# A change to a kernel

A Trainium2 kernel in Tile. Each change is traced through the code before it is run; then its result is given, and at the end why.

## The inputs

From the reference program:

~~~python
D_MODEL = 1024
BATCH = 1
SEQ = 512
DEPTH = 1
D_FF = 2816
MLSTM_HEADS = 4
MLSTM_DQK = 128
MLSTM_DV = 256
MLSTM_CHUNK = 64
CONV_WIDTH = 4
FOX_HEADS = 16
FOX_DH = 64
FOX_BLOCK = 128
N_MOD = 9
EPS = 1e-6
MLSTM_QK = MLSTM_HEADS * MLSTM_DQK
MLSTM_V = MLSTM_HEADS * MLSTM_DV
FOX_W = FOX_HEADS * FOX_DH
MIX_SPLITS = (MLSTM_QK, MLSTM_QK, MLSTM_V, MLSTM_V, MLSTM_HEADS, MLSTM_HEADS, FOX_W, FOX_W, FOX_W, FOX_HEADS, D_MODEL, D_MODEL)
MIX_WIDTH = 2 * MLSTM_QK + 2 * MLSTM_V + 2 * MLSTM_HEADS + 3 * FOX_W + FOX_HEADS + 2 * D_MODEL
kernel_name = "hybrid_mlstm_fox_macaron_adaln"
_drawn_inputs = setup_inputs
def setup_inputs(seed: int = 0) -> dict:
    key = jax.random.key(seed)
    ks = jax.random.split(key, 24)
    f32 = jnp.float32
    L = DEPTH
    D = D_MODEL
    def nrm(k, shape, scale):
        return jax.random.normal(k, shape, f32) * scale
    def gain(k, shape):
        return 1.0 + 0.05 * jax.random.normal(k, shape, f32)
    offs = _mix_offsets()
    b_mix = nrm(ks[9], (L, MIX_WIDTH), 0.02)
    b_mix = b_mix.at[:, offs[5]:offs[6]].add(jnp.linspace(3.0, 6.0, MLSTM_HEADS))
    b_mix = b_mix.at[:, offs[9]:offs[10]].add(jnp.linspace(2.0, 7.0, FOX_HEADS))
    return {
        "x": nrm(ks[0], (BATCH, SEQ, D), 1.0),
        "c": nrm(ks[1], (BATCH, D), 1.0),
        "w_ada": nrm(ks[2], (L, D, N_MOD * D), 0.5 * D ** -0.5),
        "b_ada": nrm(ks[3], (L, N_MOD * D), 0.02),
        "ffn1_norm_g": gain(ks[4], (L, D)),
        "ffn1_w_in": nrm(ks[5], (L, D, 2 * D_FF), D ** -0.5),
        "ffn1_w_out": nrm(ks[6], (L, D_FF, D), D_FF ** -0.5),
        "mix_norm_g": gain(ks[7], (L, D)),
        "w_mix": nrm(ks[8], (L, D, MIX_WIDTH), D ** -0.5),
        "b_mix": b_mix,
        "conv_w": nrm(ks[10], (L, CONV_WIDTH, 2 * MLSTM_QK), CONV_WIDTH ** -0.5),
        "conv_b": nrm(ks[11], (L, 2 * MLSTM_QK), 0.02),
        "mlstm_norm_g": gain(ks[12], (L, MLSTM_HEADS, MLSTM_DV)),
        "fox_q_norm_g": gain(ks[13], (L, FOX_HEADS, FOX_DH)),
        "fox_k_norm_g": gain(ks[14], (L, FOX_HEADS, FOX_DH)),
        "w_branch_a": nrm(ks[15], (L, MLSTM_V, D), MLSTM_V ** -0.5),
        "w_branch_b": nrm(ks[16], (L, FOX_W, D), FOX_W ** -0.5),
        "w_out": nrm(ks[17], (L, D, D), D ** -0.5),
        "ffn2_norm_g": gain(ks[18], (L, D)),
        "ffn2_w_in": nrm(ks[19], (L, D, 2 * D_FF), D ** -0.5),
        "ffn2_w_out": nrm(ks[20], (L, D_FF, D), D_FF ** -0.5),
    }
def setup_inputs(seed=0):
    import zlib
    import numpy as np
    out = dict(_drawn_inputs(seed))
    spreads = {}
    factors = {'b_ada': 3.69,
     'ffn1_norm_g': 7.629,
     'mix_norm_g': 8.0,
     'conv_b': 64.0,
     'mlstm_norm_g': 44.7,
     'fox_q_norm_g': 8.0,
     'fox_k_norm_g': 8.0,
     'ffn2_norm_g': 7.689,
     'conv_w': 3.448}
    for name, (base, spread) in spreads.items():
        noise = np.random.default_rng([zlib.crc32(name.encode()), seed]).standard_normal(out[name].shape)
        drawn = base * np.exp(spread * noise) if base else spread * noise
        out[name] = __import__('jax').numpy.asarray(drawn.astype(out[name].dtype))
    for name, factor in factors.items():
        out[name] = (out[name] * factor).astype(out[name].dtype)
    return out
~~~

## The kernel

This version passes the check below. Parts that the changes do not touch are left out, as marked.

~~~python
from contextlib import ExitStack
import concourse.bass as bass
from concourse import mybir
from concourse.masks import make_identity
F32 = mybir.dt.float32
F32R = mybir.dt.float32r
I32 = mybir.dt.int32
AF = mybir.ActivationFunctionType
ALU = mybir.AluOpType
AX = mybir.AxisListType
PSUM = bass.MemoryType.PSUM
DRAM = bass.MemoryType.DRAM
P = 128
T = 512
NT = 4
D = 1024
NK = 8
FF = 2816
NJ = 22
NJ0 = 3
EPS = 1e-6
BIG = 1e30
RSQ = (0.2740822732448578, 0.31394892930984497, 0.37500056624412537, 0.4999983012676239, 1.0)
QM, KM, VM, OM, IG, FG, QF, KF, VF, FFG, GA, GB = (
    0, 512, 1024, 2048, 3072, 3076, 3080, 4104, 5128, 6152, 6168, 7192)
R_N2, R_N3, R_CW, R_CB, R_QK, R_GG, R_MG, R_FQ, R_FK, R_OM = 0, 8, 16, 48, 56, 64, 80, 88, 96, 104
NROW = 112
W_OFF = (0, 512, 896, 1152)
P_OFF = (0, 128, 384, 768)
PT_OFF = (0, 768, 1152, 512)
MUL, ADD, SUB, MAX, MIN = ALU.mult, ALU.add, ALU.subtract, ALU.max, ALU.min
class Layer:
    def __init__(self, tc, es, A, out, dbg=None):
        self.tc, self.nc, self.es, self.A, self.out = tc, tc.nc, es, A, out
        self.dbg = dbg or {}
        pool = lambda name, **k: es.enter_context(tc.tile_pool(name=name, **k))
# ... lines 37 to 41 left out
        self.pg = pool("pg", bufs=4, space=PSUM)
# ... lines 43 to 45 left out
    def nm(self, s):
        self.n += 1
        return f"{s}_{self.n}"
    def tmp(self, pool, name):
        return pool.tile([P, 512], F32, name=self.nm(name), tag="t2", bufs=self.ntmp)
    def dump(self, name, ap):
        if name in self.dbg:
            self.nc.sync.dma_start(self.dbg[name], ap)
    def raw(self, shape, dmas):
        t = self.wp.tile(shape, F32, name=self.nm("raw"), tag="raw", bufs=3)
        for dst, src in dmas:
            self.nc.sync.dma_start(dst(t), src)
        return t
    def split(self, src, shape, eng=None):
        nc = self.nc
        hi = self.wp.tile(shape, F32R, name=self.nm("wh"), tag="wh", bufs=4)
        lo = self.wp.tile(shape, F32R, name=self.nm("wl"), tag="wl", bufs=4)
        nc.scalar.activation(hi, src, AF.Copy)
        (eng or nc.vector).tensor_tensor(lo, src, hi, op=SUB)
        return hi, lo
    def w_stat(self, w, c0):
        sh = [P, NK, P]
        r = self.raw(sh, [(lambda t: t, w[:, c0:c0 + P].rearrange("(k p) n -> p k n", p=P))])
        return self.split(r, sh)
    def w_mov(self, w, r0, c0):
        sh = [P, 2, 512]
        r = self.raw(sh, [(lambda t: t, w[r0:r0 + 2 * P, c0:c0 + 512].rearrange("(k p) n -> p k n", p=P))])
        return self.split(r, sh)
    def mm3(self, ps, lh, ll, rh, rl, start, stop):
        mm = self.nc.tensor.matmul
        mm(ps, lh, rh, start=start, stop=False)
        mm(ps, lh, rl, start=False, stop=False)
        mm(ps, ll, rh, start=False, stop=stop)
    def gbank(self, shape=(P, 512)):
        return self.pg.tile(list(shape), F32, name=self.nm("g"), tag="g")
    def tbank(self, shape=(P, 512)):
        return self.pt.tile(list(shape), F32, name=self.nm("t"), tag="t")
    def rsqrt(self, v, n):
        nc, sp = self.nc, self.sp
        y = sp.tile([P, n], F32, name=self.nm("rq"), tag=f"rq{n}", bufs=4)
        t = sp.tile([P, n], F32, name=self.nm("rt"), tag=f"rt{n}", bufs=2)
        d = sp.tile([P, n], F32, name=self.nm("rd"), tag=f"rd{n}", bufs=2)
        V = nc.vector
        V.tensor_scalar(y.bitcast(I32), v.bitcast(I32), 1, None, op0=ALU.logical_shift_right)
        V.tensor_scalar(y.bitcast(I32), y.bitcast(I32), -1, 0x5F3759DF, op0=MUL, op1=ADD)
        V.tensor_tensor(t, y, y, op=MUL)
# ... lines 92 to 99 left out
    def consts(self, tp):
        nc, cp, A = self.nc, self.cp, self.A
        row = lambda ap: ap.rearrange("o (r p) -> (o r) p", p=P)
        bm = A["b_mix"]
        self.rowsC = tp.tile([32, P], F32, name="rowsC")
        for r, ap in ((0, row(A["c"])), (8, row(A["ffn1_norm_g"])), (16, row(A["b_ada"][:, 0:2048]))):
            nc.scalar.dma_start(self.rowsC[r:r + ap.shape[0], :], ap)
        self.ident = cp.tile([P, P], F32, name="ident")
        make_identity(nc, self.ident)
        self.one = cp.tile([P, 1], F32, name="one")
        nc.gpsimd.memset(self.one, 1.0)
        self.rowsA = tp.tile([P, P], F32, name="rowsA")
        put = lambda r, ap: nc.gpsimd.dma_start(self.rowsA[r:r + ap.shape[0], :], ap)
        put(R_N2, row(A["mix_norm_g"]))
        put(R_N3, row(A["ffn2_norm_g"]))
# ... lines 115 to 118 left out
        put(R_MG, A["mlstm_norm_g"][0].rearrange("h (r p) -> (h r) p", p=P))
        put(R_FQ, A["fox_q_norm_g"][0].rearrange("(r h) p -> r (h p)", h=2))
        put(R_FK, A["fox_k_norm_g"][0].rearrange("(r h) p -> r (h p)", h=2))
        put(R_OM, row(bm[:, OM:OM + 1024]))
        self.gbias = cp.tile([96, 1], F32, name="gbias")
        nc.gpsimd.memset(self.gbias, 0.0)
        for r, o, n in ((0, IG, 4), (32, FG, 4), (64, FFG, 16)):
            nc.gpsimd.dma_start(self.gbias[r:r + n, :], bm[0, o:o + n].unsqueeze(1))
        warm = tp.tile([P, 1], F32, name="warm")
        nc.scalar.activation(warm, self.one, AF.Silu)
        self.oneR = cp.tile([P, 1], F32R, name="oneR")
        nc.scalar.activation(self.oneR, self.one, AF.Copy)
        self.mod_d = self.dp.tile([9, D], F32, name="mod_d")
    def cols(self):
        nc, cp = self.nc, self.cp
        b = self.tbank()
        nc.tensor.transpose(b[:, 0:32], self.rowsC, self.ident[:32, :32])
        self.colC = cp.tile([P, 32], F32, name="colC")
        nc.vector.tensor_copy(self.colC, b[:, 0:32])
        self.ccol = cp.tile([P, NK], F32, name="ccol")
        nc.scalar.activation(self.ccol, b[:, 0:NK], AF.Silu)
    def cols_rest(self):
        nc, cp = self.nc, self.cp
        b = self.tbank()
        nc.tensor.transpose(b[:, 0:NROW], self.rowsA[:NROW, :], self.ident[:NROW, :NROW])
        self.colA = cp.tile([P, NROW], F32, name="colA")
        nc.vector.tensor_copy(self.colA, b[:, 0:NROW])
    def x_tiles(self):
        self.x = [[self.xp.tile([P, 512], F32, name=self.nm("x"), tag=f"x{2 * tb + h}") for h in range(2)]
                  for tb in range(NT)]
    def x_load(self, src):
        for tb in range(NT):
            for h in range(2):
                self.nc.sync.dma_start(self.x[tb][h], src[tb * P:(tb + 1) * P, h * 512:(h + 1) * 512])
    def u_tiles(self):
        self.uh = [self.up.tile([P, T], F32R, name=self.nm("uh"), tag=f"uh{k}") for k in range(NK)]
        self.ul = [self.up.tile([P, T], F32R, name=self.nm("ul"), tag=f"ul{k}") for k in range(NK)]
    def x_sq(self, tb, h, junk):
        self.nc.scalar.activation(junk, self.x[tb][h], AF.Square, accum_out=self.ss[:, tb, h:h + 1])
    def xn_ffn(self, pool):
        t = pool.tile([P, 2, 512], F32, name=self.nm("xn"), tag="xn", bufs=2)
        return [t[:, h, :] for h in range(2)]
    def xn_start(self, pool):
        return [pool.tile([P, 512], F32, name=self.nm("xn"), tag="xs", bufs=8) for h in range(2)]
    def xn_branch(self, pool):
        return [pool.tile([P, 512], F32, name=self.nm("xn"), tag="yh", bufs=8) for h in range(2)]
    def ss_tile(self):
        self.ss = self.sp.tile([P, NT, 2], F32, name=self.nm("ss"), tag="ss", bufs=2)
    def xnorm(self, hf, pool):
        nc, sp = self.nc, self.sp
        v = sp.tile([P, 2], F32, name=self.nm("v"), tag="v", bufs=2)
        s2 = self.ss[:, 2 * hf:2 * hf + 2, :]
        nc.vector.tensor_scalar(v, s2[:, :, 0], 1.0 / D, EPS, op0=MUL, op1=ADD)
        nc.vector.scalar_tensor_tensor(v, s2[:, :, 1], 1.0 / D, v, op0=MUL, op1=ADD)
        r = self.rsqrt(v, 2)
        xn = []
        for i in range(2):
            x = self.x[2 * hf + i]
            d = self.xn_tiles(pool)
            nc.vector.tensor_scalar(d[0], x[0], r[:, i:i + 1], None, op0=MUL)
            nc.scalar.activation(d[1], x[1], AF.Copy, scale=r[:, i:i + 1])
            xn.append(d)
        return xn
    def u_from(self, ps, k, c0, w, G, sh, pool, start=False):
        nc = self.nc
        uf = self.tmp(pool, "uf")
        if start:
            nc.scalar.activation(uf[:, :w], ps, AF.Identity, scale=G, bias=sh)
        else:
            nc.vector.tensor_scalar(uf[:, :w], ps, G, sh, op0=MUL, op1=ADD)
        nc.scalar.activation(self.uh[k][:, c0:c0 + w], ps, AF.Identity, scale=G, bias=sh)
        (nc.gpsimd if k % 2 and not start else nc.vector).tensor_tensor(
            self.ul[k][:, c0:c0 + w], uf[:, :w], self.uh[k][:, c0:c0 + w], op=SUB)
    def norm_half(self, hf, pool, G, sh):
        nc = self.nc
        if hf == 0:
            self.u_tiles()
        xn = self.xnorm(hf, pool)
        for k2 in range(NK // 2):
            b = self.tbank()
            for kk in range(2):
                for i in range(2):
                    k = 2 * k2 + kk
                    nc.tensor.transpose(b[:, kk * 256 + i * P:kk * 256 + (i + 1) * P],
                                        xn[i][k // 4][:, k % 4 * P:(k % 4 + 1) * P], self.ident)
            for kk in range(2):
                k = 2 * k2 + kk
                self.u_from(b[:, kk * 256:(kk + 1) * 256], k, hf * 256, 256, G[:, k:k + 1], sh[:, k:k + 1], pool)
    def gemm_stat(self, ps, w, c0, c1, ks=range(NK)):
        wh, wl = w
        for k in ks:
            self.mm3(ps[:wh.shape[2], c0:c1], wh[:, k, :], wl[:, k, :],
                     self.uh[k][:, c0:c1], self.ul[k][:, c0:c1], k == 0, k == NK - 1)
    def ada_row(self, v, pool, bank):
        nc, A = self.nc, self.A
        acc = pool.tile([P, D], F32, name=self.nm("acc"), tag="xn", bufs=2)
        br = pool.tile([1, D], F32, name=self.nm("br"), tag="xn", bufs=2)
        for k in range(NK):
            r = self.raw([P, D], [(lambda t: t, A["w_ada"][0, k * P:(k + 1) * P, v * D:(v + 1) * D])])
            if k == 0:
                nc.sync.dma_start(br, A["b_ada"][:, v * D:(v + 1) * D])
                nc.vector.tensor_scalar(acc, r, self.ccol[:, 0:1], None, op0=MUL)
            else:
# ... lines 222 to 232 left out
    def mod_cols(self, v, gain):
        nc, sp, cp = self.nc, self.sp, self.cp
        r = sp.tile([16, P], F32, name=self.nm("mr"), tag="mr", bufs=1)
        nc.sync.dma_start(r, self.mod_d[v:v + 2, :].rearrange("v (k p) -> (v k) p", p=P))
        b = self.tbank()
        nc.tensor.transpose(b[:, 0:16], r, self.ident[:16, :16])
        sh = cp.tile([P, NK], F32, name=f"sh{v}")
        G = cp.tile([P, NK], F32, name=f"G{v}")
        nc.vector.tensor_copy(sh, b[:, 0:NK])
        nc.vector.scalar_tensor_tensor(G, b[:, NK:2 * NK], 1.0, gain, op0=ADD, op1=MUL)
        return G, sh
    def mod_bcast(self, v, half, pool):
        t = pool.tile([P, 512], F32, name=self.nm("gb"), tag="gb", bufs=1)
        self.nc.sync.dma_start(t, self.mod_d[v:v + 1, half * 512:(half + 1) * 512].to_broadcast([P, 512]))
        return t
    def ffn_h(self, ps_a, ps_b, j, c0, c1, hp, tp):
        nc = self.nc
        w = c1 - c0
        s = self.tmp(tp, "sl")
        nc.scalar.activation(s[:, :w], ps_a[:, c0:c1], AF.Silu)
        nc.vector.tensor_tensor(s[:, :w], ps_b[:, c0:c1], s[:, :w], op=MUL)
        nc.scalar.activation(self.hh[j][:, c0:c1], s[:, :w], AF.Copy)
        nc.vector.tensor_tensor(self.hl[j][:, c0:c1], s[:, :w], self.hh[j][:, c0:c1], op=SUB)
    def h_tiles(self, hp):
        self.hh = [hp.tile([P, T], F32R, name=self.nm("hh"), tag=f"hh{j}", bufs=1) for j in range(NJ)]
        self.hl = [hp.tile([P, T], F32R, name=self.nm("hl"), tag=f"hl{j}", bufs=1) for j in range(NJ)]
    def ffn_in(self, w_in, j0, hp, tp, extra=None):
        for j in range(j0, NJ):
            pa, pb = self.gbank(), self.gbank()
            self.gemm_stat(pa, self.w_stat(w_in, j * P), 0, T)
            self.gemm_stat(pb, self.w_stat(w_in, FF + j * P), 0, T)
            self.ffn_h(pa, pb, j, 0, T, hp, tp)
            if extra:
                extra(j)
    def ffn_in_halves(self, w_in, nj, hp, tp):
        wa = [self.w_stat(w_in, j * P) for j in range(nj)]
        wb = [self.w_stat(w_in, FF + j * P) for j in range(nj)]
        pp = [(self.gbank(), self.gbank()) for _ in range(nj)]
        for h in range(2):
            for j in range(nj):
                c0, c1 = h * 256, (h + 1) * 256
                self.gemm_stat(pp[j][0], wa[j], c0, c1)
                self.gemm_stat(pp[j][1], wb[j], c0, c1)
                self.ffn_h(pp[j][0], pp[j][1], j, c0, c1, hp, tp)
    def token_gemm(self, lhs, nk, w, half, done, tail=2, extra=None, last=None):
        nch = nk // 2
        bank = self.tbank if half == 0 else self.gbank
        ps = [bank() for _ in range(NT)]
        def step(tb, ch, wc):
            for k2 in range(2):
                k = 2 * ch + k2
                lh, ll = lhs(k)
                self.mm3(ps[tb], lh[:, tb * P:(tb + 1) * P], ll[:, tb * P:(tb + 1) * P],
                         wc[0][:, k2, :], wc[1][:, k2, :], k == 0, k == nk - 1)
# ... lines 287 to 293 left out
        for tb in range(NT):
# ... lines 295 to 298 left out
            done(tb, half, ps[tb])
    def residual(self, factor, v, half, tp, final=False):
        nc = self.nc
        g = self.mod_bcast(v, half, tp)
        def done(tb, half, ps):
            s = slice(half * 512, (half + 1) * 512)
            t = self.tmp(tp, "rs")
            nc.vector.scalar_tensor_tensor(t, ps, factor, g, op0=MUL, op1=MUL)
            x = self.x[tb][half]
            nc.vector.tensor_tensor(x, x, t, op=ADD)
            if not final:
                self.x_sq(tb, half, t)
            else:
                nc.sync.dma_start(self.out[0, tb * P:(tb + 1) * P, s], x)
        return done
    def start(self, st, tp):
        nc, A, sp, cp = self.nc, self.A, self.sp, self.cp
        w_in = A["ffn1_w_in"][0]
        self.x_tiles()
        self.x_load(A["x"][0])
        self.cols()
        self.ss_tile()
        for tb in range(NT):
            for h in range(2):
                j = self.tmp(tp, "sq")
                if h:
                    self.x_sq(tb, h, j)
                else:
                    x = self.x[tb][h]
                    nc.vector.tensor_tensor_reduce(out=j, in0=x, in1=x, scale=1.0, scalar=0.0, op0=MUL, op1=ADD,
                                                   accum_out=self.ss[:, tb, 0:1])
        self.u_tiles()
        acc_ps = [self.gbank() for _ in range(4)] + [self.tbank() for _ in range(2)]
        cb = self.tbank()
        accs = {}
        def mod(k):
            acc = [st.tile([P, 2, P], F32, name=self.nm("ac"), tag="ac", bufs=6) for _ in range(2)]
            for q in range(2):
                r = st.tile([P, 4, 2, P], F32, name=self.nm("ar"), tag="ar", bufs=15)
                for v in range(2):
                    nc.sync.dma_start(r[:, :, v, :], A["w_ada"][0][q * 512:(q + 1) * 512, v * D + k * P:v * D + (k + 1) * P]
                                      .rearrange("(i p) n -> p i n", p=P))
                for i in range(4):
                    a, cc = acc[i % 2], self.ccol[:, 4 * q + i:4 * q + i + 1]
                    if q == 0 and i < 2:
                        nc.vector.tensor_scalar(a, r[:, i], cc, None, op0=MUL)
                    else:
                        nc.vector.scalar_tensor_tensor(a, r[:, i], cc, a, op0=MUL, op1=ADD)
            nc.vector.tensor_tensor(acc[0], acc[0], acc[1], op=ADD)
            accs[k] = acc[0]
        def prep(k):
            for v in range(2):
                nc.tensor.matmul(cb[:, 2 * k + v:2 * k + v + 1], accs[k][:, v, :], self.one, start=True, stop=True)
            m = sp.tile([P, 2], F32, name=self.nm("m"), tag="m", bufs=4)
            nc.vector.tensor_tensor(m, cb[:, 2 * k:2 * k + 2], self.colC[:, 16:32].rearrange("p (v k) -> p k v", v=2)[:, k, :], op=ADD)
            nc.vector.scalar_tensor_tensor(m[:, 1:2], m[:, 1:2], 1.0, self.colC[:, 8 + k:9 + k], op0=ADD, op1=MUL)
            sh = [P, 2, NJ0 * P]
            wr = self.raw(sh, [(lambda t, i=i: t[:, i, :],
                                w_in[k * P:(k + 1) * P, i * FF:i * FF + NJ0 * P]) for i in range(2)])
            wh, wl = self.split(wr, sh, nc.gpsimd)
            b = self.tbank()
            for tb in range(NT):
                nc.tensor.transpose(b[:, tb * P:(tb + 1) * P], xn[tb][k // 4][:, k % 4 * P:(k % 4 + 1) * P], self.ident)
            self.u_from(b, k, 0, T, m[:, 1:2], m[:, 0:1], tp, True)
            return wh, wl
        xn = self.xnorm(0, st) + self.xnorm(1, st)
        mod(0)
        nxt = prep(0)
        mod(1)
        for k in range(NK):
            wh, wl = nxt
            if k + 2 < NK:
                mod(k + 2)
            if k + 1 < NK:
                nxt = prep(k + 1)
            for j in range(NJ0):
                for i in range(2):
                    s = slice(j * P, (j + 1) * P)
                    self.mm3(acc_ps[2 * j + i], wh[:, i, s], wl[:, i, s], self.uh[k], self.ul[k], k == 0, k == NK - 1)
        self.cols_rest()
        return acc_ps
    def gates(self, mp, yp):
        nc, A, cp = self.nc, self.A, self.cp
        w = A["w_mix"][0]
        sh = [P, NK, 96]
        r = self.wp.tile(sh, F32, name="rawg", tag="raw", bufs=3)
        nc.gpsimd.memset(r, 0.0)
        for c, o, n in ((0, IG, 4), (32, FG, 4), (64, FFG, 16)):
            nc.sync.dma_start(r[:, :, c:c + n], w[:, o:o + n].rearrange("(k p) n -> p k n", p=P))
        ps = self.gbank()
        self.gemm_stat(ps, self.split(r, sh), 0, T)
        t = lambda n, p=96: mp.tile([p, T], F32, name=n, tag=n, bufs=1)
        zf, e, l, F = t("gz"), t("ge"), t("gl"), t("gF")
        nc.vector.tensor_scalar(zf, ps[:96, :], self.gbias, None, op0=ADD)
        nc.scalar.activation(e, zf, AF.Abs)
        nc.scalar.activation(e, e, AF.Exp, scale=-1.0)
        nc.scalar.activation(l, e, AF.Ln, bias=1.0)
        nc.vector.scalar_tensor_tensor(l, zf, 0.0, l, op0=MIN, op1=SUB)
        nc.gpsimd.memset(e, 0.0)
        nc.vector.tensor_tensor_scan(F, l, e, 0.0, op0=ADD, op1=ADD)
        fs, M, gm = t("gfs", 4), t("gM", 4), t("ggm", 64)
        nc.gpsimd.memset(gm, 0.0)
        nc.scalar.activation(fs, F[32:36, :], AF.Copy)
        nc.vector.tensor_tensor(gm[0:4, :], zf[0:4, :], fs, op=SUB)
        nc.vector.tensor_tensor_scan(M, gm[0:4, :], gm[0:4, :], 0.0, op0=MAX, op1=MAX)
        nc.vector.tensor_tensor(fs, fs, M, op=ADD)
        nc.scalar.activation(gm[32:36, :], fs, AF.Exp, scale=-1.0)
        b = self.tbank()
        for tb in range(NT):
            nc.tensor.transpose(b[:, tb * 64:(tb + 1) * 64], gm[:, tb * P:(tb + 1) * P], self.ident[:64, :64])
        self.gcol = yp.tile([P, NT, 64], F32, name="gcol")
        nc.vector.tensor_copy(self.gcol, b[:, 0:256].rearrange("p (b c) -> p b c", b=NT))
        af = t("gaf", 80)
        nc.scalar.activation(af[64:80, :], F[64:80, :], AF.Copy, scale=-8.0)
        self.M_d = self.dp.tile([4, T], F32, name="M_d")
        self.A_d = self.dp.tile([16, T], F32, name="A_d")
        nc.sync.dma_start(self.M_d, M)
        nc.sync.dma_start(self.A_d, af[64:80, :])
    def qk_conv(self, m, ps, ap, tp):
        nc, ca = self.nc, self.colA
        z = tp.tile([P, T + 4], F32, name=self.nm("cz"), tag="cz", bufs=2)
        y = tp.tile([P, T], F32, name=self.nm("cy"), tag="cy", bufs=2)
# ... lines 421 to 427 left out
        hi = ap.tile([P, T], F32R, name=self.nm("qkh"), tag="qk", bufs=16)
        lo = ap.tile([P, T], F32R, name=self.nm("qkl"), tag="qk", bufs=16)
        nc.scalar.activation(hi, y, AF.Copy)
        nc.vector.tensor_tensor(lo, y, hi, op=SUB)
        self.qk[m] = (hi, lo)
    def bias_bcast(self, pieces, ip):
        t = ip.tile([P, 512], F32, name=self.nm("bb"), tag="bb", bufs=1)
        c = 0
        for o, n in pieces:
            self.nc.sync.dma_start(t[:, c:c + n], self.A["b_mix"][0:1, o:o + n].to_broadcast([P, n]))
            c += n
        return t
    def u_gemm_tokens(self, chunks, width, done):
        ps = [self.gbank() for _ in range(NT)]
        for n, make in enumerate(chunks):
            wh, wl, k0, cnt = make()
            for tb in range(NT):
                s = slice(tb * P, (tb + 1) * P)
                for i in range(cnt):
                    k = k0 + i
                    self.mm3(ps[tb][:, :width], self.uh[k][:, s], self.ul[k][:, s], wh[:, i, :], wl[:, i, :],
                             k == 0, k == NK - 1)
                if n == len(chunks) - 1:
                    done(tb, ps[tb])
                if tb % 2:
                    yield
    def v_mlstm(self, half, ap, ip):
        nc, w = self.nc, self.A["w_mix"][0]
        bb = self.bias_bcast([(VM + half * 512, 512)], ip)
        vt = []
        for i in range(2):
            pair = [ap.tile([P, NT, 258], F32R, name=self.nm("vm"), tag="vm", bufs=6) for _ in range(2)]
# ... lines 460 to 462 left out
        def done(tb, ps):
            f = self.tmp(ip, "vf")
            nc.vector.tensor_tensor(f, ps, bb, op=ADD)
            for i in range(2):
                hi, lo = vt[i]
                s = slice(i * 256, (i + 1) * 256)
                nc.scalar.activation(hi[:, tb, 0:256], f[:, s], AF.Copy)
                nc.vector.tensor_tensor(lo[:, tb, 0:256], f[:, s], hi[:, tb, 0:256], op=SUB)
        def mk(ch):
            def make():
                wh, wl = self.w_mov(w, ch * 256, VM + half * 512)
                return wh, wl, 2 * ch, 2
            return make
        self.vt[2 * half:2 * half + 2] = vt
        yield from self.u_gemm_tokens([mk(c) for c in range(4)], 512, done)
    def mlstm_w(self, h, ip):
        nc, sp = self.nc, self.sp
        (qh, ql), (kh, kl) = self.qk[h], self.qk[4 + h]
        Mb = ip.tile([P, T], F32, name=self.nm("Mb"), tag="bc", bufs=4)
        nc.sync.dma_start(Mb, self.M_d[h:h + 1, :].to_broadcast([P, T]))
        Mm = ip.tile([P, T], F32, name=self.nm("Mm"), tag="bc", bufs=4)
        b4 = lambda t: t.rearrange("p (b t) -> p b t", b=NT)
        nc.gpsimd.tensor_tensor(b4(Mm), b4(Mb), self.maskM[:, None, :].to_broadcast([P, NT, P]), op=ADD)
        W = ip.tile([P, 1280], F32, name=self.nm("W"), tag="p6", bufs=5)
        Wh = ip.tile([P, 1280], F32R, name=self.nm("Wh"), tag="p6", bufs=5)
        Wl = ip.tile([P, 1280], F32R, name=self.nm("Wl"), tag="p6", bufs=5)
# ... lines 489 to 504 left out
        self.W[h] = (Wh, Wl)
    def mlstm_h(self, h, ip):
        nc, sp = self.nc, self.sp
        (Wh, Wl), (vh, vl) = self.W[h], self.vt[h]
        ss = sp.tile([P, NT], F32, name=self.nm("hs"), tag="hs", bufs=2)
        hs = []
        for tb in range(NT):
            if tb % 2 == 0:
                h2 = ip.tile([P, 2, 256], F32, name=self.nm("hn"), tag="bc", bufs=4)
# ... lines 514 to 517 left out
            d = sp.tile([P, 1], F32, name=self.nm("d"), tag="d", bufs=4)
# ... lines 519 to 523 left out
            j = ip.tile([P, 256], F32, name=self.nm("hj"), tag="t2", bufs=3)
            nc.scalar.activation(j, hn, AF.Square, accum_out=ss[:, tb:tb + 1])
            hs.append(hn)
        v = sp.tile([P, NT], F32, name=self.nm("hv"), tag="hv", bufs=2)
        nc.vector.tensor_scalar(v, ss, 1.0 / 256, EPS, op0=MUL, op1=ADD)
        r = self.rsqrt(v, NT)
        for tb in range(NT):
            nc.vector.tensor_scalar(hs[tb], hs[tb], r[:, tb:tb + 1], None, op0=MUL)
            nc.sync.dma_start(self.h_d[tb * P:(tb + 1) * P, h * 256:(h + 1) * 256], hs[tb])
    def fox_qkv(self, g, ip):
        nc, sp, w = self.nc, self.sp, self.A["w_mix"][0]
        o = g * 256
        bb = self.bias_bcast([(QF + o, 256), (KF + o, 256)], ip)
        tok = [ip.tile([P, 512], F32, name=self.nm("tk"), tag="tok", bufs=4) for _ in range(NT)]
        ss = sp.tile([P, NT, 8], F32, name=self.nm("fs"), tag="fs", bufs=2)
        def done(tb, ps):
            nc.vector.tensor_tensor(tok[tb], ps, bb, op=ADD)
            j = self.tmp(ip, "fj")
            nc.scalar.activation(j, tok[tb], AF.Square)
            nc.vector.tensor_reduce(ss[:, tb, :], j.rearrange("p (h d) -> p h d", h=8), AX.X, ADD)
        def mk(ch):
            def make():
                sh = [P, 2, 512]
                rows = w[ch * 256:(ch + 1) * 256]
                r = self.raw(sh, [(lambda t, i=i: t[:, :, i * 256:(i + 1) * 256],
                                   rows[:, c + o:c + o + 256].rearrange("(k p) n -> p k n", p=P))
                                  for i, c in enumerate((QF, KF))])
                wh, wl = self.split(r, sh)
                return wh, wl, 2 * ch, 2
            return make
        yield from self.u_gemm_tokens([mk(c) for c in range(4)], 512, done)
        v = sp.tile([P, NT * 8], F32, name=self.nm("fv"), tag="fv", bufs=2)
        nc.vector.tensor_scalar(v, ss.rearrange("p b h -> p (b h)"), 1.0 / 64, EPS, op0=MUL, op1=ADD)
        r = self.rsqrt(v, NT * 8)
        for tb in range(NT):
            t3 = tok[tb].rearrange("p (h d) -> p h d", h=8)
            nc.gpsimd.tensor_tensor(t3, t3, r[:, tb * 8:(tb + 1) * 8].unsqueeze(2).to_broadcast([P, 8, 64]), op=MUL)
        bv = self.bias_bcast([(VF + o, 256)], ip)
        vt = [ip.tile([P, NT, 2, P], F32R, name=self.nm("fvt"), tag="vm", bufs=6) for _ in range(2)]
        def donev(tb, ps):
            f = ip.tile([P, 256], F32, name=self.nm("vg"), tag="t2", bufs=3)
            nc.vector.tensor_tensor(f, ps[:, :256], bv[:, :256], op=ADD)
            for pr in range(2):
                f2 = f[:, pr * P:(pr + 1) * P].rearrange("p (h d) -> p h d", h=2)
                nc.scalar.activation(vt[pr][:, tb, :, 0:64], f2, AF.Copy)
                nc.gpsimd.tensor_tensor(vt[pr][:, tb, :, 64:P], f2, vt[pr][:, tb, :, 0:64], op=SUB)
        def mkv(ch):
            def make():
                sh = [P, 4, 256]
                r = self.raw(sh, [(lambda t: t, w[ch * 512:(ch + 1) * 512, VF + o:VF + o + 256]
                                   .rearrange("(k p) n -> p k n", p=P))])
                wh, wl = self.split(r, sh)
                return wh, wl, 4 * ch, 4
            return make
        self.fx[g] = (tok, vt)
        yield from self.u_gemm_tokens([mkv(c) for c in range(2)], 256, donev)
    def fox_t(self, g, ap):
        nc = self.nc
        tok, vt = self.fx[g]
        qk = []
        for pr in range(2):
            d = []
            for i, R in ((0, R_FQ), (1, R_FK)):
                c = i * 256 + pr * P
                b = self.tbank()
                for tb in range(NT):
                    nc.tensor.transpose(b[:, tb * P:(tb + 1) * P], tok[tb][:, c:c + P], self.ident)
                gc = self.colA[:, R + 2 * g + pr:R + 2 * g + pr + 1]
                hi = ap.tile([P, T], F32R, name=self.nm("fh"), tag="qk", bufs=16)
                lo = ap.tile([P, T], F32R, name=self.nm("fl"), tag="qk", bufs=16)
                nc.scalar.activation(hi, b, AF.Copy, scale=gc)
                nc.vector.scalar_tensor_tensor(lo, b, gc, hi, op0=MUL, op1=SUB)
                d.append((hi, lo))
            qk.append(d)
        self.fx[g] = (qk, vt)
    def fox_s(self, h, ip):
        nc, sp = self.nc, self.sp
        g, i = h // 4, h % 4
        pr, hb = i // 2, (i % 2) * 64
        (qh, ql), (kh, kl) = self.fx[g][0][pr]
        rows = slice(hb, hb + 64)
        A0 = ip.tile([P, T], F32, name=self.nm("A0"), tag="bc", bufs=4)
        nc.sync.dma_start(A0, self.A_d[h:h + 1, :].to_broadcast([P, T]))
        Am = ip.tile([P, T], F32, name=self.nm("Am"), tag="bc", bufs=4)
        b4 = lambda t: t.rearrange("p (b t) -> p b t", b=NT)
        nc.gpsimd.tensor_tensor(b4(Am), b4(A0), self.maskF[:, None, :].to_broadcast([P, NT, P]), op=ADD)
        S = ip.tile([P, 1280], F32, name=self.nm("S"), tag="p6", bufs=5)
        mn = sp.tile([P, NT, 2], F32, name=self.nm("mn"), tag="mn", bufs=4)
        sm = sp.tile([P, NT], F32, name=self.nm("sm"), tag="sm", bufs=4)
        for qb in range(NT):
            w = max(256, (qb + 1) * P)
            s = slice(qb * P, (qb + 1) * P)
            ps = self.tbank()
            self.mm3(ps[:, :w], qh[rows, s], ql[rows, s], kh[rows, :w], kl[rows, :w], True, True)
            o = P_OFF[qb]
            nc.vector.tensor_tensor_reduce(out=S[:, o + qb * P:o + (qb + 1) * P], in0=ps[:, s], in1=Am[:, s],
                                           scale=-0.125, scalar=3e38, op0=ADD, op1=MIN, accum_out=mn[:, qb, 0:1])
            m = mn[:, qb, 0:1]
            if qb:
                nc.vector.tensor_tensor_reduce(out=S[:, o:o + qb * P], in0=ps[:, :qb * P], in1=A0[:, :qb * P],
                                               scale=-0.125, scalar=m, op0=ADD, op1=MIN, accum_out=mn[:, qb, 1:2])
                m = mn[:, qb, 1:2]
            ws = slice(o, o + (qb + 1) * P)
            nc.scalar.activation(S[:, ws], S[:, ws], AF.Exp, scale=-1.0, bias=m, accum_out=sm[:, qb:qb + 1])
        self.S[h] = (S, sm)
    def fox_p(self, h, ip):
        nc = self.nc
        S, sm = self.S[h]
        nc.vector.reciprocal(sm, sm)
        for qb in range(NT):
            ws = slice(P_OFF[qb], P_OFF[qb] + (qb + 1) * P)
            nc.vector.tensor_scalar(S[:, ws], S[:, ws], sm[:, qb:qb + 1], None, op0=MUL)
        Ph = ip.tile([P, 1408], F32R, name=self.nm("Ph"), tag="p6", bufs=5)
        Pl = ip.tile([P, 1408], F32R, name=self.nm("Pl"), tag="p6", bufs=5)
        nc.scalar.activation(Ph[:, 512:640], self.ident, AF.Copy, scale=0.0)
        nc.scalar.activation(Pl[:, 512:640], self.ident, AF.Copy, scale=0.0)
        def evac(b, n, o):
            nc.scalar.activation(Ph[:, o:o + n], b[:, :n], AF.Copy)
            nc.vector.tensor_tensor(Pl[:, o:o + n], b[:, :n], Ph[:, o:o + n], op=SUB)
        tr = lambda b, c, qb, kb: nc.tensor.transpose(b[:, c:c + P], S[:, P_OFF[qb] + kb * P:P_OFF[qb] + (kb + 1) * P], self.ident)
        b = self.tbank()
        for qb in range(NT):
            tr(b, qb * P, qb, 0)
        evac(b, 512, 0)
        b = self.tbank()
        tr(b, 0, 3, 3)
        for qb in range(1, NT):
            tr(b, qb * P, qb, 1)
        evac(b, 512, 640)
        b = self.tbank()
        for qb in range(2, NT):
            tr(b, (qb - 2) * P, qb, 2)
        evac(b, 256, 1152)
        self.S[h] = (Ph, Pl)
# ... lines 658 to 660 left out
        pr, hb = i // 2, (i % 2) * 64
        rows = slice(hb, hb + 64)
        vt = self.fx[g][1]
# ... lines 664 to 675 left out
    def y_a(self, m, ap, ip):
        nc = self.nc
        ps = self.gbank()
        w = self.w_stat(self.A["w_mix"][0], OM + m * P)
        self.gemm_stat(ps, w, 0, T, range(0, 4))
        yield
        self.gemm_stat(ps, w, 0, T, range(4, 8))
        th = self.tmp(ip, "th")
        nc.scalar.activation(th, ps, AF.Tanh, scale=0.5, bias=self.hom[:, m:m + 1])
        nc.gpsimd.tensor_scalar(th, th, 0.5, 0.5, op0=MUL, op1=ADD)
        ht = ip.tile([P, NT, P], F32, name=self.nm("ht"), tag="tok", bufs=4)
        nc.sync.dma_start(ht, self.h_d[:, m * P:(m + 1) * P].rearrange("(b p) n -> p b n", p=P))
        b = self.tbank()
        for tb in range(NT):
            nc.tensor.transpose(b[:, tb * P:(tb + 1) * P], ht[:, tb, :], self.ident)
        ya = ap.tile([P, T], F32, name=self.nm("ya"), tag="qk", bufs=16)
        nc.vector.scalar_tensor_tensor(ya, b, self.colA[:, R_MG + m:R_MG + m + 1], th, op0=MUL, op1=MUL)
        self.ya[m] = ya
        yield
    def branch(self, m, i, bp, dst):
        nc, A = self.nc, self.A
        ps = self.gbank()
        self.gemm_stat(ps, self.w_stat(A["w_mix"][0], (GA, GB)[i] + m * P), 0, T)
        sg = bp.tile([P, T], F32, name=self.nm("sg"), tag="sg", bufs=2)
        nc.scalar.activation(sg, ps, AF.Sigmoid, bias=self.colA[:, R_GG + 8 * i + m:R_GG + 8 * i + m + 1])
        ps = self.gbank()
        wh, wl = self.w_stat(A[("w_branch_a", "w_branch_b")[i]][0], m * P)
# ... lines 703 to 705 left out
        nc.vector.tensor_tensor(dst, ps, sg, op=MUL)
        return dst
    def split_y(self, ys, bp):
        nc = self.nc
        self.y = []
        for y in ys:
            hi = bp.tile([P, T], F32R, name=self.nm("yh"), tag="yh", bufs=8)
            lo = bp.tile([P, T], F32R, name=self.nm("yl"), tag="yl", bufs=8)
            nc.scalar.activation(hi, y, AF.Copy)
            nc.vector.tensor_tensor(lo, y, hi, op=SUB)
            self.y.append((hi, lo))
    def run(self):
        nc, tc, A = self.nc, self.tc, self.A
        gain = lambda r: self.colA[:, r:r + NK]
        self.x_d = self.dp.tile([T, D], F32, name="x_d")
        self.h_d = self.dp.tile([T, D], F32, name="h_d")
        self.ntmp, self.xn_tiles = 5, self.xn_start
        with tc.tile_pool(name="f1t", bufs=1) as tp:
            self.consts(tp)
            with tc.tile_pool(name="st", bufs=1) as st:
                acc_ps = self.start(st, tp)
            self.xn_tiles = self.xn_ffn
            with tc.tile_pool(name="f1h", bufs=1) as hp:
# ... lines 729 to 732 left out
                def extra(j):
                    next(ada, None)
                    if j % 3:
                        next(ada, None)
# ... lines 737 to 759 left out
        yp = ys.enter_context(tc.tile_pool(name="y", bufs=1))
        self.ya = [None] * NK
        self.yb = [self.xp.tile([P, T], F32, name=f"yb{m}", tag=f"x{m}") for m in range(NK)]
        self.qk = [None] * 8
        w_mix = A["w_mix"][0]
        with tc.tile_pool(name="gates", bufs=1) as mp:
# ... lines 766 to 770 left out
            for m in range(4):
                self.qk_conv(m, pp[m], yp, mp)
            self.gates(mp, yp)
            for m in range(4, 8):
                ps = self.gbank()
                self.gemm_stat(ps, self.w_stat(w_mix, m * P), 0, T)
                self.qk_conv(m, ps, yp, mp)
        with tc.tile_pool(name="att", bufs=1) as ip:
            self.maskM = ip.tile([P, P], F32, name="maskM")
            self.maskF = ip.tile([P, P], F32, name="maskF")
            for t, fill, sgn in ((self.maskM, BIG, 1), (self.maskF, -BIG, -1)):
                nc.gpsimd.memset(t, 0.0)
                nc.gpsimd.affine_select(t, t, pattern=[[sgn, P]], compare_op=ALU.is_ge, fill=fill,
                                        base=0, channel_multiplier=-sgn)
            self.onz = ip.tile([P, NT, 2], F32, name="onz")
            nc.gpsimd.memset(self.onz[:, :, 0:1], 1.0)
            nc.gpsimd.memset(self.onz[:, :, 1:2], 0.0)
            self.hom = ip.tile([P, NK], F32, name="hom")
            nc.vector.tensor_scalar(self.hom, self.colA[:, R_OM:R_OM + NK], 0.5, None, op0=MUL)
            self.vt, self.W, self.fx, self.S = [None] * 4, {}, {}, {}
            def advance(gen, n):
                for _ in range(n):
                    next(gen, None)
            advance(self.v_mlstm(0, ip, ip), 99)
            for h0, n, fill in ((0, 2, self.v_mlstm(1, ip, ip)), (2, 3, self.fox_qkv(0, ip))):
                for f, h in ((self.mlstm_w, h0), (self.mlstm_w, h0 + 1), (self.mlstm_h, h0), (self.mlstm_h, h0 + 1)):
                    f(h, ip)
                    advance(fill, n)
                advance(fill, 99)
            for n in range(18):
                if n % 4 == 0 and n < 16:
                    advance(fill, 99)
                    g = n // 4
                    self.fox_t(g, yp)
                    fill = self.fox_qkv(g + 1, ip) if g < 3 else (s for m in range(NK) for s in self.y_a(m, yp, ip))
                if 1 <= n < 17:
                    self.fox_p(n - 1, ip)
                    advance(fill, 1)
                if n >= 2:
                    self.fox_o(n - 2, ip)
                    advance(fill, 1)
                if n < 16:
                    self.fox_s(n, ip)
                    advance(fill, 1)
            advance(fill, 99)
            for m in range(NK):
                self.dump(f"ya_{m}", self.ya[m])
                self.dump(f"yb_{m}", self.yb[m])
        self.ntmp, self.xn_tiles = 4, self.xn_branch
        with tc.tile_pool(name="br", bufs=1) as bp:
            self.mh = [bp.tile([P, T], F32R, name=f"mh{m}") for m in range(NK)]
            self.ml = [bp.tile([P, T], F32R, name=f"ml{m}") for m in range(NK)]
            self.split_y(self.ya, bp)
            ta = []
            for m in range(NK):
                ta.append(self.branch(m, 0, bp, yp.tile([P, T], F32, name=self.nm("ta"), tag="qk", bufs=16)))
            self.split_y(self.yb, bp)
            for m in range(NK):
                t = self.branch(m, 1, bp, None)
                nc.gpsimd.tensor_tensor(t, t, ta[m], op=ADD)
                nc.scalar.activation(self.mh[m], t, AF.Copy)
                nc.vector.tensor_tensor(self.ml[m], t, self.mh[m], op=SUB)
            self.x_tiles()
            self.x_load(self.x_d)
# ... lines 835 to 843 left out
        with tc.tile_pool(name="f2t", bufs=1) as tp, tc.tile_pool(name="f2h", bufs=1) as hp:
# ... lines 845 to 852 left out
_INS = ["x", "c", "w_ada", "b_ada", "ffn1_norm_g", "ffn1_w_in", "ffn1_w_out", "mix_norm_g", "w_mix", "b_mix",
        "conv_w", "conv_b", "mlstm_norm_g", "fox_q_norm_g", "fox_k_norm_g", "w_branch_a", "w_branch_b", "w_out",
        "ffn2_norm_g", "ffn2_w_in", "ffn2_w_out"]
def hybrid_layer_kernel(tc, A, out, dbg=None):
    with ExitStack() as es:
        Layer(tc, es, A, out, dbg).run()
def kernel(**inputs):
# ... lines 860 to 864 left out
    arrays, A = {}, {}
    for name in _INS:
        a = np.ascontiguousarray(inputs[name])
        arrays[f"in_{name}_dram"] = a
        A[name] = nc.dram_tensor(f"in_{name}_dram", a.shape, mybir.dt.from_np(a.dtype), kind="ExternalInput").ap()
    out = nc.dram_tensor("out_0_dram", (1, T, D), F32, kind="ExternalOutput").ap()
# ... lines 871 to 875 left out
~~~

## The check

Each version is built for the chip and then run in the instruction-level simulator with its race detector on. The run must end, and the outputs must be finite and agree with the reference within bounds. A version can fail by a data race, a semaphore race, a deadlock, NaN or inf, wrong values, a read of memory that it has not written, or a refusal by the build. The simulator fills memory that was never written with NaN and refuses most reads of bytes that still belong to an earlier tile. Tile gives a tile its slot at its first write; tiles of one tag take their slots in the order in which the code first writes them, while other ready work may be reordered; a deadlock over slots is found when the kernel is built. The race detector takes semaphore waits and drains, with what follows from them, as order. Queue order serves between TensorE's matmuls and transposes, except in the row-tile case below; on another engine it does not order a compute instruction's write after an earlier compute instruction's read, whatever the distance. It also counts as data races, when nothing orders them, two engines on one PSUM bank and 32-partition quadrant, reads included; two matmuls from different row tiles of one tiling mode into one bank and quadrant; and two Pool instructions in which different Q7 cores both read or both write the same 16 partitions, the cores being counted from each operand's start partition. A wait on an engine's compute instruction covers its earlier compute instructions. Most reads of SBUF or PSUM bytes last written under another tensor's name are refused, padding included.

## Change 1, to the kernel above

~~~diff
--- before.py
+++ after.py
@@ -56,11 +56,14 @@
         for dst, src in dmas:
             self.nc.sync.dma_start(dst(t), src)
         return t
-    def split(self, src, shape, eng=None):
+    def split(self, src, shape, eng=None, hi_v=False):
         nc = self.nc
         hi = self.wp.tile(shape, F32R, name=self.nm("wh"), tag="wh", bufs=4)
         lo = self.wp.tile(shape, F32R, name=self.nm("wl"), tag="wl", bufs=4)
-        nc.scalar.activation(hi, src, AF.Copy)
+        if hi_v:
+            nc.vector.tensor_copy(hi, src)
+        else:
+            nc.scalar.activation(hi, src, AF.Copy)
         (eng or nc.vector).tensor_tensor(lo, src, hi, op=SUB)
         return hi, lo
     def w_stat(self, w, c0):
@@ -135,6 +138,7 @@
         nc.tensor.transpose(b[:, 0:32], self.rowsC, self.ident[:32, :32])
         self.colC = cp.tile([P, 32], F32, name="colC")
         nc.vector.tensor_copy(self.colC, b[:, 0:32])
+        nc.vector.scalar_tensor_tensor(self.colC[:, 24:32], self.colC[:, 24:32], 1.0, self.colC[:, 8:16], op0=ADD, op1=MUL)
         self.ccol = cp.tile([P, NK], F32, name="ccol")
         nc.scalar.activation(self.ccol, b[:, 0:NK], AF.Silu)
     def cols_rest(self):
@@ -182,12 +186,12 @@
     def u_from(self, ps, k, c0, w, G, sh, pool, start=False):
         nc = self.nc
         uf = self.tmp(pool, "uf")
+        nc.scalar.activation(self.uh[k][:, c0:c0 + w], ps, AF.Identity, scale=G, bias=sh)
         if start:
-            nc.scalar.activation(uf[:, :w], ps, AF.Identity, scale=G, bias=sh)
+            self.last_uf = nc.scalar.activation(uf[:, :w], ps, AF.Identity, scale=G, bias=sh)
         else:
             nc.vector.tensor_scalar(uf[:, :w], ps, G, sh, op0=MUL, op1=ADD)
-        nc.scalar.activation(self.uh[k][:, c0:c0 + w], ps, AF.Identity, scale=G, bias=sh)
-        (nc.gpsimd if k % 2 and not start else nc.vector).tensor_tensor(
+        (nc.gpsimd if (k == 0 if start else k % 2) else nc.vector).tensor_tensor(
             self.ul[k][:, c0:c0 + w], uf[:, :w], self.uh[k][:, c0:c0 + w], op=SUB)
     def norm_half(self, hf, pool, G, sh):
         nc = self.nc
@@ -331,6 +335,20 @@
         acc_ps = [self.gbank() for _ in range(4)] + [self.tbank() for _ in range(2)]
         cb = self.tbank()
         accs = {}
+        bt = {}
+        def turn(k, tbs):
+            if k not in bt:
+                bt[k] = self.tbank()
+            for tb in tbs:
+                nc.tensor.transpose(bt[k][:, tb * P:(tb + 1) * P], xn[tb][k // 4][:, k % 4 * P:(k % 4 + 1) * P], self.ident)
+        def mod0():
+            for v in range(2):
+                r = st.tile([P, NK, P], F32, name=self.nm("ar"), tag="ar", bufs=15)
+                nc.sync.dma_start(r, A["w_ada"][0][:, v * D:v * D + P].rearrange("(i p) n -> p i n", p=P))
+                turn(0, (v,))
+                turn(1, (v,))
+                for i in range(NK):
+                    nc.tensor.matmul(cb[:, 128 * (v + 1):128 * (v + 2)], r[:, i, :], self.ccol[:, i:i + 1].to_broadcast([P, P]), start=i == 0, stop=i == NK - 1)
         def mod(k):
             acc = [st.tile([P, 2, P], F32, name=self.nm("ac"), tag="ac", bufs=6) for _ in range(2)]
             for q in range(2):
@@ -346,35 +364,53 @@
                         nc.vector.scalar_tensor_tensor(a, r[:, i], cc, a, op0=MUL, op1=ADD)
             nc.vector.tensor_tensor(acc[0], acc[0], acc[1], op=ADD)
             accs[k] = acc[0]
+        sh = [P, 2, NJ0 * P]
+        raws = {}
+        def load(k):
+            raws[k] = self.raw(sh, [(lambda t, i=i: t[:, i, :],
+                                     w_in[k * P:(k + 1) * P, i * FF:i * FF + NJ0 * P]) for i in range(2)])
         def prep(k):
-            for v in range(2):
+            for v in range(2 if k else 0):
                 nc.tensor.matmul(cb[:, 2 * k + v:2 * k + v + 1], accs[k][:, v, :], self.one, start=True, stop=True)
             m = sp.tile([P, 2], F32, name=self.nm("m"), tag="m", bufs=4)
-            nc.vector.tensor_tensor(m, cb[:, 2 * k:2 * k + 2], self.colC[:, 16:32].rearrange("p (v k) -> p k v", v=2)[:, k, :], op=ADD)
-            nc.vector.scalar_tensor_tensor(m[:, 1:2], m[:, 1:2], 1.0, self.colC[:, 8 + k:9 + k], op0=ADD, op1=MUL)
-            sh = [P, 2, NJ0 * P]
-            wr = self.raw(sh, [(lambda t, i=i: t[:, i, :],
-                                w_in[k * P:(k + 1) * P, i * FF:i * FF + NJ0 * P]) for i in range(2)])
-            wh, wl = self.split(wr, sh, nc.gpsimd)
-            b = self.tbank()
-            for tb in range(NT):
-                nc.tensor.transpose(b[:, tb * P:(tb + 1) * P], xn[tb][k // 4][:, k % 4 * P:(k % 4 + 1) * P], self.ident)
-            self.u_from(b, k, 0, T, m[:, 1:2], m[:, 0:1], tp, True)
+            wr = raws.pop(k)
+            if k:
+                nc.vector.tensor_tensor(m[:, 0:1], cb[:, 2 * k:2 * k + 1], self.colC[:, 16 + k:17 + k], op=ADD)
+                nc.vector.tensor_scalar(m[:, 1:2], cb[:, 2 * k + 1:2 * k + 2], self.colC[:, 8 + k:9 + k], self.colC[:, 24 + k:25 + k], op0=MUL, op1=ADD)
+            else:
+                nc.scalar.activation(m[:, 0:1], cb[:, 128:129], AF.Identity, bias=self.colC[:, 16:17])
+                nc.scalar.activation(m[:, 1:2], cb[:, 256:257], AF.Identity, scale=self.colC[:, 8:9], bias=self.colC[:, 24:25])
+            turn(k, range(NT) if k > 1 else (2, 3))
+            if k:
+                wh, wl = self.split(wr, sh, nc.gpsimd)
+            self.u_from(bt[k], k, 0, T, m[:, 1:2], m[:, 0:1], tp, True)
+            if not k:
+                wh, wl = self.split(wr, sh, nc.gpsimd, True)
             return wh, wl
         xn = self.xnorm(0, st) + self.xnorm(1, st)
-        mod(0)
+        for i in range(24):
+            nc.tensor.transpose(cb[:, 128:256], self.ident, self.ident)
+        mod0()
+        load(0)
+        mod(1)
+        load(1)
         nxt = prep(0)
-        mod(1)
         for k in range(NK):
             wh, wl = nxt
             if k + 2 < NK:
                 mod(k + 2)
-            if k + 1 < NK:
-                nxt = prep(k + 1)
-            for j in range(NJ0):
-                for i in range(2):
-                    s = slice(j * P, (j + 1) * P)
-                    self.mm3(acc_ps[2 * j + i], wh[:, i, s], wl[:, i, s], self.uh[k], self.ul[k], k == 0, k == NK - 1)
+                load(k + 2)
+            uh, ul = self.uh[k], self.ul[k]
+            todo = [(b, p) for b in range(2 * NJ0) for p in range(3)]
+            if k < 3:
+                todo.sort(key=lambda t: t[1])
+            for n, (b, p) in enumerate(todo):
+                s = slice(b // 2 * P, (b // 2 + 1) * P)
+                mm = nc.tensor.matmul(acc_ps[b], (wl if p == 1 else wh)[:, b % 2, s], ul if p == 2 else uh,
+                                      start=k == 0 and p == 0, stop=k == NK - 1 and p == 2)
+                if n == 6 and k + 1 < NK:
+                    with self.tc.issue_after(self.last_uf.ins), self.tc.issue_after(mm.ins):
+                        nxt = prep(k + 1)
         self.cols_rest()
         return acc_ps
     def gates(self, mp, yp):
@@ -577,30 +613,33 @@
             return make
         self.fx[g] = (tok, vt)
         yield from self.u_gemm_tokens([mkv(c) for c in range(2)], 256, donev)
-    def fox_t(self, g, ap):
+    def fox_t(self, p, ap):
         nc = self.nc
+        g, pr = p // 2, p % 2
         tok, vt = self.fx[g]
-        qk = []
-        for pr in range(2):
-            d = []
-            for i, R in ((0, R_FQ), (1, R_FK)):
-                c = i * 256 + pr * P
-                b = self.tbank()
-                for tb in range(NT):
-                    nc.tensor.transpose(b[:, tb * P:(tb + 1) * P], tok[tb][:, c:c + P], self.ident)
-                gc = self.colA[:, R + 2 * g + pr:R + 2 * g + pr + 1]
-                hi = ap.tile([P, T], F32R, name=self.nm("fh"), tag="qk", bufs=16)
-                lo = ap.tile([P, T], F32R, name=self.nm("fl"), tag="qk", bufs=16)
-                nc.scalar.activation(hi, b, AF.Copy, scale=gc)
-                nc.vector.scalar_tensor_tensor(lo, b, gc, hi, op0=MUL, op1=SUB)
-                d.append((hi, lo))
-            qk.append(d)
-        self.fx[g] = (qk, vt)
+        lohi = (slice(0, 64), slice(64, P))
+        new = lambda n: ap.tile([P, T], F32R, name=self.nm(n), tag="qk", bufs=16)
+        q, k, kl = [new("fq") for _ in range(2)], [new("fk") for _ in range(2)], new("fl")
+        for i, R in ((0, R_FQ), (1, R_FK)):
+            c = i * 256 + pr * P
+            b = self.tbank()
+            for tb in range(NT):
+                nc.tensor.transpose(b[:, tb * P:(tb + 1) * P], tok[tb][:, c:c + P], self.ident)
+            gc = self.colA[:, R + p:R + p + 1]
+            for h in range(2):
+                own, oth = lohi[h], lohi[1 - h]
+                d = (q, k)[i][h]
+                nc.scalar.activation(d[own, :], b[own, :], AF.Copy, scale=gc[own, :])
+                lo = q[h][oth, :] if i == 0 else kl[own, :]
+                nc.vector.scalar_tensor_tensor(lo, b[own, :], gc[own, :], d[own, :], op0=MUL, op1=SUB)
+                if i:
+                    nc.gpsimd.tensor_copy(k[h][oth, :], k[h][own, :])
+        self.qkt[p] = (q, k, kl)
     def fox_s(self, h, ip):
         nc, sp = self.nc, self.sp
-        g, i = h // 4, h % 4
-        pr, hb = i // 2, (i % 2) * 64
-        (qh, ql), (kh, kl) = self.fx[g][0][pr]
+        hb = h % 2 * 64
+        q, k, kl = self.qkt[h // 2]
+        q, k = q[h % 2], k[h % 2]
         rows = slice(hb, hb + 64)
         A0 = ip.tile([P, T], F32, name=self.nm("A0"), tag="bc", bufs=4)
         nc.sync.dma_start(A0, self.A_d[h:h + 1, :].to_broadcast([P, T]))
@@ -614,7 +653,8 @@
             w = max(256, (qb + 1) * P)
             s = slice(qb * P, (qb + 1) * P)
             ps = self.tbank()
-            self.mm3(ps[:, :w], qh[rows, s], ql[rows, s], kh[rows, :w], kl[rows, :w], True, True)
+            nc.tensor.matmul(ps[:, :w], q[:, s], k[:, :w], start=True, stop=False)
+            nc.tensor.matmul(ps[:, :w], q[rows, s], kl[rows, :w], start=False, stop=True)
             o = P_OFF[qb]
             nc.vector.tensor_tensor_reduce(out=S[:, o + qb * P:o + (qb + 1) * P], in0=ps[:, s], in1=Am[:, s],
                                            scale=-0.125, scalar=3e38, op0=ADD, op1=MIN, accum_out=mn[:, qb, 0:1])
@@ -787,7 +827,7 @@
             nc.gpsimd.memset(self.onz[:, :, 1:2], 0.0)
             self.hom = ip.tile([P, NK], F32, name="hom")
             nc.vector.tensor_scalar(self.hom, self.colA[:, R_OM:R_OM + NK], 0.5, None, op0=MUL)
-            self.vt, self.W, self.fx, self.S = [None] * 4, {}, {}, {}
+            self.vt, self.W, self.fx, self.qkt, self.S = [None] * 4, {}, {}, {}, {}
             def advance(gen, n):
                 for _ in range(n):
                     next(gen, None)
@@ -801,8 +841,9 @@
                 if n % 4 == 0 and n < 16:
                     advance(fill, 99)
                     g = n // 4
-                    self.fox_t(g, yp)
                     fill = self.fox_qkv(g + 1, ip) if g < 3 else (s for m in range(NK) for s in self.y_a(m, yp, ip))
+                if n % 2 == 0 and n < 16:
+                    self.fox_t(n // 2, yp)
                 if 1 <= n < 17:
                     self.fox_p(n - 1, ip)
                     advance(fill, 1)
~~~

### Trace

1. The hunks, in order.
- `split`: option `hi_v` writes `hi` (F32R, tag `wh`) by a VectorE copy.
- `cols`: `colC[:, 24:32]` is rewritten in place as (b + 1) · gain.
- `u_from`: the `uh` write moves first; with `start`, `ul[0]` goes to GpSimd.
- `start`: new `turn` (PSUM tag `t`, tiles `bt[k]`), `mod0` (tag `ar`, matmuls into `cb[:, 128:384]`), `load` (tag `raw`), a rewritten `prep`, 24 transposes into `cb[:, 128:256]`, a reordered matmul loop with `issue_after`.
- `fox_t`: runs per head pair, takes five `qk` tiles, stacks hi and lo on partition halves, adds a GpSimd copy.
- `fox_s`: two matmuls replace `mm3`.

2. Is the modulation arithmetic kept? The old scale was (cb + b + 1) · g, with b in `colC[:, 24 + k]` and g in `colC[:, 8 + k]`. The new form is cb · g + `colC[:, 24 + k]`, and `cols` has set that column to (b + 1) · g. The two are equal. The shift is still cb + `colC[:, 16 + k]`. All SBUF operands start at partition 0, and both pointer scalars are F32.

3. Does `mod0` accumulate correctly? `r` is [128, 8, 128] F32, 4096 bytes a partition, the same as the [128, 4, 2, 128] tiles of tag `ar`. For v = 0 the output is `cb[:, 128:256]`, for v = 1 `cb[:, 256:384]`. `start=i == 0` opens each group, and the v = 0 group ends at i = 7 before v = 1 starts. The Trainium skill, PSUM — Partial Sum Buffer, states that a first matmul clears the bits of the bank but not its data. So column 128 keeps its sum for `prep(0)`. The interleaved `turn` calls write `bt[0]` and `bt[1]`, which are other tiles. Later `prep(k)` writes columns 2k and 2k + 1, from 2 to 15, apart from 128 to 384. The moving operand is a step-0 broadcast of `ccol`; the Trainium skill does not say whether TensorE takes one.

4. Are PSUM slots of tag `t` enough? `pg` has 4 banks, which leaves at most 4 for `pt`; its line is left out. Live through the loop are `acc_ps[4]`, `acc_ps[5]` and `cb`. Slots are given at first write, in this order: `cb`, `bt[0]`, `bt[1]` in `mod0`, then `acc_ps[4]` at k = 0, n = 4, and `acc_ps[5]` at n = 5.
- `cb`, `bt[0]`, `bt[1]` hold three slots; `acc_ps[4]` takes the fourth.
- `acc_ps[5]` needs `bt[0]` released. Its last readers are the two activations in `u_from` of `prep(0)`, traced before the loop, so the slot frees.
- `prep(1)` at n = 6 finishes `bt[1]` with blocks (2, 3) and reads it.
- `bt[2]` is first written in `prep(2)`, at k = 1, and takes the slot of `bt[1]`. From there to `bt[7]` one slot rotates.
No cycle forms with four slots. `bt[0]` gets blocks 0 and 1 in `mod0` and 2 and 3 in `prep(0)`, so all 512 columns are written before the read.

5. Does the reordered loop keep the sums? For k < 3 the stable sort gives p = 0 for b = 0 to 5, then p = 1, then p = 2. Each `acc_ps[b]` meets p = 0 first, which carries `start` at k = 0. At k = 7 the order is unsorted and p = 2 is last per bank, carrying `stop`. The products are wh·uh, wl·uh and wh·ul, as in `mm3`. `b // 2` and `b % 2` match the old j and i. `uh[k + 1]` is written at n = 6 of trip k, before trip k + 1.

6. Tag `raw` has 3 slots. `load(0)` and `load(1)` hold two, `prep(0)` releases the first, and `load(2)` fits. At k = 5, `load(7)` comes while raw 6 awaits `prep(6)`: two live.

7. Does stacked `fox_t` give the right scores? Take h = 0: `own` is 0:64 and `oth` is 64:128. `q[0]` holds hi in 0:64 and lo in 64:128. `k[0]` is meant to hold hi in both halves, and `kl` holds lo in each head's own half. The first matmul in `fox_s` contracts 128 partitions and gives qh·kh + ql·kh. The second, on `rows`, gives qh·kl. That is the `mm3` set. `R + p` equals the old `R + 2 * g + pr`. The two matmuls write one bank in different tiling modes, 128 rows and 64 rows, so the row-tile rule for one mode does not apply and TensorE queue order holds.

8. The VectorE line `scalar_tensor_tensor(lo, b[own, :], gc[own, :], d[own, :], ...)` has its SBUF inputs `gc` and `d` on the same start partition, which is what the back end compares.

9. Is the GpSimd copy ordered against its neighbour? `nc.gpsimd.tensor_copy(k[h][oth, :], k[h][own, :])` runs twice per call, with no other Pool instruction traced between.
- h = 0: reads `k[0][0:64]`, writes `k[0][64:128]`.
- h = 1: reads `k[1][64:128]`, writes `k[1][0:64]`.
Cores are counted from each operand's start, so in both copies cores 0 to 3 serve both operands. The race rule needs the same 16 partitions read or written by different cores. The first copy reads 0:64 and the second 64:128; the writes are 64:128 and 0:64. Read against read and write against write do not overlap, and the tiles differ. A full-width Pool instruction reads or writes 64:80 by core 4, but none touches `k[h]`. No race follows between these two.

10. Is that copy legal? The Trainium skill, GPSIMD Engine Reference, states that core k owns partitions 16k to 16k + 15 for ordinary compute, yet the check counts cores from each operand's start, which admits shifted operands. The copy reads F32R and writes F32R, both in SBUF. The skill states no rule for that on Pool. This stays open.

11. Tag `qk` has 16 slots. Each `fox_t` takes five, released after `fox_s(2p + 1)`. The mLSTM tiles are released before the loop. For g = 3, `y_a` adds `ya` tiles that persist: three advances a step, two per tile, from n = 12. By n = 14 three `ya` are live, and `fox_t(7)` adds five, with five of p = 6 at most still held: 13.

12. Tag `tok` has 4 slots, all filled by one group's tokens. Now `fox_t(2g + 1)` reads `tok` of group g at n = 4g + 2, while `fill` for group g + 1 advances from n = 4g. The first `tok` write comes in `done` on the last chunk. Two yields per chunk mean six advances cover chunks 0 to 2, and the seventh writes `tok`.
- g = 0: n = 0 gives 1 advance, n = 1 gives 2; safe.
- g = 1: n = 4 and n = 5 give 3 each, six in all. `fox_t(3)` at n = 6 precedes the seventh. `self.fx[g]` is indexed by g, so it is not overwritten. g = 2 is the same.

13. g = 3 differs, since `fill` is `y_a`. At n = 12 the first advance runs half a gemm. The second, after `fox_o(10)`, writes `ht` with `tag="tok", bufs=4` by DMA. All four slots hold group 3's tokens until `fox_t(7)` at n = 14. `ht` must wait for those transposes. They are ready work on their inputs, but each needs `b = self.tbank()`, tag `t`. In code order the `y_a` bank `b` is first written before them, by transposes that read `ht`. Tiles of one tag are first written in code order, so the bank of `fox_t(7)` waits for the bank of `y_a(0)`. That bank waits for `ht`, and `ht` waits for a `tok` slot that only `fox_t(7)` frees. In the old code `fox_t(g)` released all four tokens before `fill` began. The cycle is closed.

14. Weighing. The slot cycle of step 13 holds on every schedule and would be found at build as a deadlock. The broadcast operand of step 3 and the Pool copy of step 10 are only possible refusals, which could come earlier, during tracing. The forecast is a deadlock over `tok` and `t`.

Verdict before the run: it deadlocks (chance of passing: 7 in 100).

### Result

The version deadlocked.

~~~text
DeadlockException: Deadlock detected!
Tile x_1570_8657 (needed by I-8665, InstDMACopy from kernel.py::156) is waiting for a slot of tag 'x0' of pool 'x' (bufs=1); all of that tag's slots are held by yb0_3212.
Tile x_1571_8658 (needed by I-8666, InstDMACopy from kernel.py::156) is waiting for a slot of tag 'x1' of pool 'x' (bufs=1); all of that tag's slots are held by yb1_3213.
Tile x_1572_8659 (needed by I-8667, InstDMACopy from kernel.py::156) is waiting for a slot of tag 'x2' of pool 'x' (bufs=1); all of that tag's slots are held by yb2_3214.
Tile x_1573_8660 (needed by I-8668, InstDMACopy from kernel.py::156) is waiting for a slot of tag 'x3' of pool 'x' (bufs=1); all of that tag's slots are held by yb3_3215.
Tile x_1574_8661 (needed by I-8669, InstDMACopy from kernel.py::156) is waiting for a slot of tag 'x4' of pool 'x' (bufs=1); all of that tag's slots are held by yb4_3216.
Tile ht_1254_6874 (needed by I-6875, InstDMACopy from kernel.py::727) is waiting for a slot of tag 'tok' of pool 'att' (bufs=4); all of that tag's slots are held by tk_1123_6190, tk_1124_6191, tk_1125_6192, tk_1126_6193.
Tile A0_1320_7177 (needed by I-7178, InstDMACopy from kernel.py::645) is waiting for a slot of tag 'bc' of pool 'att' (bufs=4); all of that tag's slots are held by A0_1257_6883, A0_1285_7015, Am_1258_6885, Am_1286_7017.
Tile x_1575_8662 (needed by I-8670, InstDMACopy from kernel.py::156) is waiting for a slot of tag 'x5' of pool 'x' (bufs=1); all of that tag's slots are held by yb5_3217.
Tile g_1366_7391 (needed by I-7398, InstMatmult from kernel.py::79) is waiting for a slot of tag 'g' of pool 'pg' (bufs=4); all of that tag's slots are held by g_1281_6996, g_1310_7122, g_1329_7207, g_1344_7290.
Tile wh_1415_7623 (needed by I-7625, InstActivation from kernel.py::66) is waiting for a slot of tag 'wh' of pool 'w' (bufs=4); all of that tag's slots are held by wh_1368_7394, wh_1380_7461, wh_1405_7557, wh_1410_7590.
[cut]
~~~

## Trying a fix

Step 13 found it. The printed part names `ht_1254_6874` waiting for `tok`, whose four slots `tk_1123_6190` to `tk_1126_6193` hold for `fox_t(7)`; the `x`, `bc`, `g` and `wh` lines look like followers. The repair supplies `fox_t(7)` at n = 12, before any `y_a` advance.

~~~diff
--- before.py
+++ after.py
@@ -843,6 +843,8 @@
                     g = n // 4
                     fill = self.fox_qkv(g + 1, ip) if g < 3 else (s for m in range(NK) for s in self.y_a(m, yp, ip))
-                if n % 2 == 0 and n < 16:
+                if n % 2 == 0 and n < 14:
                     self.fox_t(n // 2, yp)
+                if n == 12:
+                    self.fox_t(7, yp)
                 if 1 <= n < 17:
                     self.fox_p(n - 1, ip)
~~~

At n = 12 both transposing calls precede the first `y_a` advance, so `tok` frees without `ht`. Tag `qk` holds ten pair tiles plus at most three `ya` tiles through n = 13, below 16; groups 0 to 2 keep their order. The Pool copies in `fox_t`, shifted to partition 64, stay: if other full-width Pool work counts against them, a race that the deadlock hid would show. That risk weighs about as much as the cure. Chance of passing: 50 in 100.

The patched version passed the check.

The run confirms that placing both group 3 calls before the first `y_a` advance removes the deadlock, and that the race which the forecast feared from the Pool copies is not reported; it does not show what orders those copies, and no chip ran it. The patch cures the fault and gives up only the two-step deferral of `fox_t(7)`.

## Why change 1 failed

The rule that decides the case is Tile's own: tiles of one tag are first written in code order. It puts the bank of `y_a`, filled by transposes that read `ht`, ahead of the banks of the deferred `fox_t(7)`. The message as printed shows the `tok` wait and no `t` wait, so that link rests on the rule and the code order.

In the kernel before the change, `self.fox_t(g, yp)` read both pairs before `fill` was replaced and advanced, so the tokens were free when `ht` asked for a slot.

The build yields no kernel.

On a chip. The build stops while the instructions are being ordered, so no program exists and nothing reaches a chip.

The trace in hindsight. Step 13 decided it: the `ht` write at the second advance of n = 12, four held `tok` slots, and the `t` order. The counts of steps 11 and 12 hold (13 `qk` tiles; 1 + 2 and 3 + 3 advances).

Step 4 assumed four slots for `pt`, whose line is left out; the patched version leaves `start` alone and passed, so the banks there suffice. Step 11's release of the mLSTM tiles rests on the partly left-out `mlstm_w`.

The broadcast operand of step 3 and the Pool copy of step 10 both stand in the patched version, so the check accepts them; on a chip neither was run. Step 9 set full-width Pool instructions aside because none touches `k[h]`, but the check names partitions, not tiles. The pairing with the full-width Pool add that writes `Am` in `fox_s` was left unexamined. The run reports no race there, without showing what orders the two.

To carry over. When a change moves the last reader of a full tag later in the code, list every new tile of that tag traced before it, on each loop trip including the last, where the filler differs.
